# A change to a kernel

A Trainium2 kernel in raw Bass. Each change is traced through the code before it is run; then its result is given, and at the end why.

## The inputs

From the reference program:

~~~python
D_MODEL = 1024
BATCH = 1
SEQ = 256
DEPTH = 2
N_EVEN = (DEPTH + 1) // 2
N_ODD = DEPTH // 2
DEEPNORM_ALPHA = (2 * DEPTH) ** 0.25
DEEPNORM_BETA = (8 * DEPTH) ** -0.25
LN_EPS = 1e-5
RMS_EPS = 1e-6
SWA_HEADS = 8
SWA_KV_HEADS = 2
SWA_HEAD_DIM = 64
SWA_WINDOW = 128
SWA_BLOCK = 128
ROPE_DIM = SWA_HEAD_DIM // 4
ROPE_THETA = 500000.0
DN_HEADS = 4
DN_HEAD_DIM = 128
DN_CONV = 4
DN_CHUNK = 64
DN_QKV = 3 * DN_HEADS * DN_HEAD_DIM
EVEN_SPLITS = (SWA_HEADS * SWA_HEAD_DIM, SWA_KV_HEADS * SWA_HEAD_DIM, SWA_KV_HEADS * SWA_HEAD_DIM,
               DN_HEADS * DN_HEAD_DIM, DN_HEADS * DN_HEAD_DIM, DN_HEADS * DN_HEAD_DIM,
               DN_HEADS * DN_HEAD_DIM, DN_HEADS, DN_HEADS)
EVEN_PROJ = sum(EVEN_SPLITS)
MIX_WIDTH = SWA_HEADS * SWA_HEAD_DIM + DN_HEADS * DN_HEAD_DIM
SSM_D_INNER = 2 * D_MODEL
SSM_HEAD_DIM = 64
SSM_HEADS = SSM_D_INNER // SSM_HEAD_DIM
SSM_GROUPS = 4
SSM_STATE = 128
SSM_CONV = 4
SSM_CHUNK = 128
FFN_DIM = 2816
N_EXPERTS = 8
~~~

The reference program's inputs, by name, type and shape:

~~~text
x: float32 [1, 256, 1024]
ln_g: float32 [2, 2, 1024]
ln_b: float32 [2, 2, 1024]
even_w_in: float32 [1, 1024, 2824]
swa_sinks: float32 [1, 8]
dn_conv_w: float32 [1, 4, 1536]
dn_a_log: float32 [1, 4]
dn_dt_bias: float32 [1, 4]
dn_norm_w: float32 [1, 128]
even_w_out: float32 [1, 1024, 1024]
ssm_w_in: float32 [1, 1024, 5152]
ssm_conv_w: float32 [1, 4, 3072]
ssm_conv_b: float32 [1, 3072]
ssm_dt_bias: float32 [1, 32]
ssm_a_log: float32 [1, 32]
ssm_d: float32 [1, 32]
ssm_norm_w: float32 [1, 2048]
ssm_w_out: float32 [1, 2048, 1024]
ffn_w_gate: float32 [1, 1024, 2816]
ffn_w_up: float32 [1, 1024, 2816]
ffn_w_down: float32 [1, 2816, 1024]
moe_w_router: float32 [1, 1024, 8]
moe_b_router: float32 [1, 8]
moe_w_gate: float32 [1, 8, 1024, 3584]
moe_w_up: float32 [1, 8, 1024, 3584]
moe_w_down: float32 [1, 8, 3584, 1024]
~~~

## The kernel

This version passes the check below. Parts that the changes do not touch are left out, as marked.

~~~python
from contextlib import ExitStack
import numpy as np
import concourse.bass as bass
from concourse import mybir
ALU = mybir.AluOpType
ACT = mybir.ActivationFunctionType
F32 = mybir.dt.float32
BF16 = mybir.dt.bfloat16
F32R = mybir.dt.float32r
I32 = mybir.dt.int32
U32 = mybir.dt.uint32
AX = mybir.AxisListType.X
P = 128
SEQ = 256
TT = SEQ // P
D = 1024
KD = D // P
DEPTH = 2
ALPHA = (2 * DEPTH) ** 0.25
LN_EPS, RMS_EPS = 1e-5, 1e-6
# ... lines 21 to 32 left out
SI = 2048
SH, SD, SG, SN = 32, 64, 4, 128
NX = SI // P
NXBC = NX + 2 * SG
# ... lines 37 to 46 left out
RING = 4
PIECE = 2048
RAW = 7
CUT = 3
RAW_D = 6
# ... lines 52 to 68 left out
PROJ = []
# ... lines 70 to 72 left out
N2 = N1 + len(PROJ)
N_OUT = NX // 2
# ... lines 75 to 114 left out
def build(nc, dram, out, limit=99):
    with ExitStack() as ctx:
        def sb(name, shape, dt=F32):
            return ctx.enter_context(nc.sbuf_tensor(name, [P] + shape, dt))
        sems = {}
        def sem(name):
            if name not in sems:
                sems[name] = ctx.enter_context(nc.semaphore(name))
            return sems[name]
        ps = ctx.enter_context(nc.psum_tensor("ps", [P, 8, 512], F32))
# ... lines 125 to 128 left out
        ones = sb("ones", [P])
        x_tok = sb("x_tok", [TT, D])
# ... lines 131 to 150 left out
        nhalf = sb("nhalf", [TT])
        eps_rms = sb("eps_rms", [1])
# ... lines 153 to 155 left out
        raw = sb("raw", [RAW, PIECE])
        w_hi = sb("w_hi", [CUT, PIECE], F32R)
        w_lo = sb("w_lo", [CUT, PIECE], F32R)
# ... lines 159 to 166 left out
        with ExitStack() as late:
            y_hi = late.enter_context(nc.sbuf_tensor("y_hi", [P, NX, SEQ], F32R))
# ... lines 169 to 197 left out
        def ssm_nw(j):
            return pcol[:, P + CONV * NDN + j:P + CONV * NDN + j + 1]
# ... lines 200 to 209 left out
        CUT_END = RAW * PIECE + 2 * CUT * PIECE + 2 * KD * SEQ - RING * SLOT
        top = [0]
        def take(*shape, at=None):
            n = int(np.prod(shape))
            if at is not None:
                top[0] = at
            a = arena[:, top[0]:top[0] + n]
            top[0] += n
            assert top[0] <= 27200, top[0]
            if len(shape) == 2:
                a = a.rearrange("p (a b) -> p a b", b=shape[1])
            if len(shape) == 3:
                a = a.rearrange("p (a b c) -> p a b c", b=shape[1], c=shape[2])
            return a
# ... lines 224 to 250 left out
        qT = take(4, SEQ)
        s = take(AH, 384, at=0)
        kT = take(SEQ)
# ... lines 254 to 276 left out
        xdt = take(TT, SI, at=0)
        xdec = take(SI)
        Btok = take(SG * SN)
        state = take(SI)
        seg = take(2, 8, P)
        MT = take(2, 8, P)
        cb = take(8, P)
        xbcT = take(NXBC, SEQ, at=CUT_END)
# ... lines 285 to 292 stand in the diff
            return (xT_hi, xT_lo)[k.start // KD][:, k.start % KD:k.start % KD + k.stop - k.start, :]
        sz = take(TT, SH)
        sdt = take(TT, SH)
        saz = take(TT, SH)
        se2 = take(TT, SH)
        dA = take(TT, SH)
        sea = take(SH)
# ... lines 300 to 305 stand in the diff
            return ap.unsqueeze(1).to_broadcast([P, n, ap.shape[1]])
        def slot(i):
            return ring[:, i * SLOT:(i + 1) * SLOT]
        w_in0, w_out0 = dram["even_w_in"][0], dram["even_w_out"][0]
        w_in1, w_out1 = dram["ssm_w_in"][0], dram["ssm_w_out"][0]
        def cols(w, a, n):
            return w.rearrange("(k p) n -> p k n", p=P)[:, :, a:a + n]
        def rows(w, a, n):
            return w.rearrange("(k p) n -> p k n", p=P)[:, a:a + n, :]
        pieces0 = {n: cols(w_in0, B0 + 2 * P * q, 2 * P) for q, n in enumerate(N_DN)}
        for n, at, width in ((N_GATE, G0, 512), (N_Q, Q0, 512), (N_KV, K0, 256)):
# ... lines 317 to 323 stand in the diff
        d_lo_made = sem("dense_lo_made")
        d_piece_used = sem("dense_piece_used")
        def piece_size(n):
            return PIECE // 2 if isinstance(n, int) and N_KV <= n < N0 else PIECE
        def raw_before(i):
            return 16 * len(range(i, NPRE, RAW_D)) if i < RAW_D else 0
        block = ctx.enter_context(nc.Block())
        @block.sync
        def _(sp):
            sp.dma_start(x_tok[:, 0, :], dram["x"][0, 0:P, :]).then_inc(sem("x_loaded"), 16)
# ... lines 334 to 337 left out
            def unit(src, i):
                fill(slot(i)[:, :].rearrange("p (k n) -> p k n", n=D), src, loaded[i])
            wg, wu, wd = dram["ffn_w_gate"][0], dram["ffn_w_up"][0], dram["ffn_w_down"][0]
            def piece(n, i, src):
                sp.wait_ge(d_lo_made, n + 1)
                k, width = src.shape[1], src.shape[2]
                sp.dma_start(raw[:, i, 0:k * width].rearrange("p (k n) -> p k n", k=k), src).then_inc(raw_loaded[i], 16)
# ... lines 345 to 348 left out
            sp.sem_inc(d_lo_made, RAW_D)
            for n in range(N0):
                piece(n, n % RAW_D, pieces0[n])
                if n == RAW_D - 1:
# ... lines 353 to 355 left out
            sp.wait_ge(d_lo_made, RAW_D + N0)
            unit(*out_units[0])
            sp.wait_ge(d_piece_used, CUT + N0)
            unit(*out_units[1])
            if limit < 2:
# ... lines 361 to 371 left out
            piece(N1 - 1, (N1 - 1) % RAW_D, d_piece(FSTEPS - 1))
            if limit < 3:
# ... lines 374 to 383 left out
            for i in range(RAW):
                if i < RAW_D:
                    sp.wait_ge(d_lo_made, RAW_D + (NPRE - 1 - (NPRE - 1 - i) % RAW_D) + 1)
                sp.sem_inc(lo_made, 1)
            def load_piece(e, it, n, j, what, half):
# ... lines 389 to 394 left out
                sp.dma_start(raw[:, i, :].rearrange("p (k n) -> p k n", k=src.shape[1]), src).then_inc(raw_loaded[i], 16)
# ... lines 396 to 423 left out
            more = sp.value_load(over[0:1, 0:1].bitcast(I32), min_val=0, max_val=SEQ)
# ... lines 425 to 432 left out
        def _(pool):
            pool.memset(ones[:, :], 1.0).then_inc(sem("pool_set"), 1)
            pool.memset(zerob[:, :], 0.0).then_inc(sem("pool_set"), 1)
            pool.memset(nhalf[:, :], -0.5).then_inc(sem("pool_set"), 1)
# ... lines 437 to 446 left out
            small(prow_b[CONV * NDN:CONV * NDN + NX, :], dram["ssm_norm_w"][0].rearrange("(j p) -> j p", p=P))
            small(prow_b[CONV * NDN + NX:CONV * NDN + NX + NXBC, :], dram["ssm_conv_b"][0].rearrange("(j p) -> j p", p=P))
            small(prow_a[0:CONV * NXBC, :], dram["ssm_conv_w"][0].rearrange("k (j p) -> (k j) p", p=P))
# ... lines 450 to 456 left out
            pool.wait_ge(d_lo_made, RAW_D + CUT)
            small(w_dt[:, :, :], cols(w_in1, SI + NXBC * P, SH), "params_loaded")
# ... lines 459 to 463 left out
            def join(n):
                pool.wait_ge(sem("xT_lo_made"), 4 * (n + 1))
                pool.tensor_tensor(xT[:, :, :], xT_hi[:, :, :].bitcast(F32), xT_lo[:, :, :].bitcast(F32), ALU.add
                                   ).then_inc(sem("xT_joined"), 1)
            join(0)
            for n in range(2 * DEPTH):
                if n >= limit:
                    break
# ... lines 472 to 479 stand in the diff
            act.dma_start(x_tok[:, 1, :], dram["x"][0, P:2 * P, :]).then_inc(sem("x_loaded"), 16)
            def load_ln(n):
                act.wait_ge(sem("ln_done"), TT * n)
                act.dma_start(ln_gb[:, 0], dram["ln_g"][n // 2][n % 2].partition_broadcast(P)).then_inc(sem("ln_loaded"), 16)
                act.dma_start(ln_gb[:, 1], dram["ln_b"][n // 2][n % 2].partition_broadcast(P)).then_inc(sem("ln_loaded"), 16)
            def turn_high(n):
                for b in range(4):
                    t, q = b // 2, b % 2
                    act.wait_ge(sem("x_turned"), 4 * n + b + 1)
                    act.copy(xT_hi[:, 4 * q:4 * q + 4, t * P:(t + 1) * P], ps[:, b, :].rearrange("p (k t) -> p k t", k=4)
                             ).then_inc(sem("xT_hi_made"), 1)
            def dense_high(n, i, c, rounds):
                act.wait_ge(raw_loaded[i], 16 * rounds)
                act.wait_ge(d_piece_used, n + 1)
                size = piece_size(n)
                act.copy(w_hi[:, c, 0:size], raw[:, i, 0:size]).then_inc(sem("dense_hi_made"), 1)
            def turn_copies(n, quarters):
                for b in quarters:
                    t, q = b // 2, b % 2
                    act.wait_ge(sem("x_turned"), 4 * n + b + 1)
                    act.copy(xT[:, 4 * q:4 * q + 4, t * P:(t + 1) * P], ps[:, b, :].rearrange("p (k t) -> p k t", k=4)
                             ).then_inc(sem("xT_copied"), 1)
            act_step = [0]
            def link(ins):
                act_step[0] += 1
                ins.then_inc(sem("act_step"), 1)
                act.wait_ge(sem("act_step"), act_step[0])
            turn_high(0)
            for n in range(CUT):
                dense_high(n, n, n, 1)
            for m in range(N0):
                n = m + CUT
                if n < N0:
                    dense_high(n, n % RAW_D, n % CUT, n // RAW_D + 1)
# ... lines 514 to 517 left out
                if m == N_GATE + 1:
                    act.wait_ge(d_piece_used, CUT + m + 1)
# ... lines 520 to 522 left out
            act.activation(eadn[:, :], dn_al[:, :], ACT.Exp).then_inc(sem("dn_eb"), 1)
            act.wait_ge(sem("dn_z"), 1)
            act.activation(adn[:, :, :], adn[:, :, :], ACT.Exp, scale=-1.0).then_inc(sem("dn_e1"), 1)
            act.activation(ebdn[:, :, :], ba[:, :, 0:DH], ACT.Exp, scale=-1.0).then_inc(sem("dn_eb"), 1)
            act.wait_ge(sem("dn_e1"), 1)
            act.activation(e2dn[:, :, :], adn[:, :, :], ACT.Ln, bias=1.0).then_inc(sem("dn_e2"), 1)
            for b in range(4):
                act.wait_ge(sem("dn_ss"), b + 1)
                act.activation(rn[:, 512 * b:512 * b + 512], ps[:, b, :], ACT.Ln, bias=eps_rms[:, 0:1]).then_inc(sem("norm_ln"), 1)
            for b in range(4):
                act.wait_ge(sem("norm_ln"), b + 1)
                act.activation(rn[:, 512 * b:512 * b + 512], rn[:, 512 * b:512 * b + 512], ACT.Exp, scale=-0.5).then_inc(sem("dn_rn"), 1)
            act.wait_ge(sem("dn_cols"), 1)
            act.activation(dke[:, :], ddk[:, :], ACT.Exp).then_inc(sem("dn_dke"), 1)
            act.activation(egc1[:, :], ngc[:, 1, :], ACT.Exp, scale=-1.0).then_inc(sem("dn_dke"), 1)
# ... lines 538 to 542 left out
            def exponentials(n):
# ... lines 544 to 548 left out
                if n == 1:
                    act.activation(sdx[:, :, :], sdx[:, :, :], ACT.Exp).then_inc(sem("att_exp"), 1)
            def copy_p(b):
                act.wait_ge(sem("p_turned"), b + 1)
                act.copy(pT[:, 4 * b:4 * b + 4, :], ps[:, 7, :].rearrange("p (k t) -> p k t", k=4)).then_inc(sem("pT_copied_act"), 1)
            def copy_mix(b):
                act.wait_ge(sem("att_out"), b + 1)
                act.copy(mixT[:, 2 * b:2 * b + 2, :], ps[:, 6 + b, :].rearrange("p (k t) -> p k t", k=2)).then_inc(sem("mix_att"), 1)
# ... lines 557 to 572 left out
            for lv in range(1, LEVELS):
                for t in range(TT):
                    act.wait_ge(sem("inv_P"), 2 * lv + t + 1)
                    act.copy(Pm[:, t * DH:(t + 1) * DH, :], ps[:, t, :].rearrange("p (h c) -> p h c", h=DH)).then_inc(sem("inv_P_copied"), 1)
# ... lines 577 to 579 left out
            act.copy(wT[:, :, :], ps[:, 2, :].rearrange("p (h c) -> p h c", h=DH)).then_inc(sem("dn_w_copied"), 1)
            act.wait_ge(sem("dn_S"), 1)
            act.copy(S1[:, :, :], ps[:, 4, :].rearrange("p (h c) -> p h c", h=DH)).then_inc(sem("dn_S_copied"), 1)
            act.wait_ge(sem("dn_oss"), 1)
            link(act.activation(orn[:, :], oss[:, :], ACT.Ln, bias=eps_rms[:, 0:1], scale=1.0 / DD))
            act.activation(orn[:, :], orn[:, :], ACT.Exp, scale=-0.5).then_inc(sem("dn_orn"), 1)
            act.wait_ge(sem("o_turned"), 2)
            act.copy(mixT[:, 4:8, P:2 * P], ps[:, 1, :].rearrange("p (h c) -> p h c", h=DH)).then_inc(sem("mix_dn"), 1)
# ... lines 588 to 592 left out
            for n in range(N0, N0 + CUT):
                dense_high(n, n % RAW_D, n % CUT, n // RAW_D + 1)
            load_ln(1)
            turn_high(1)
            def ffn_silu(b, step):
                act.wait_ge(d_piece_used, 3 * step + (CUT + N0 + 2))
                act.activation(sg[:, b, :], ps[:, 2 * b, :], ACT.Silu).then_inc(sem("ffn_silu"), 1)
            with act.Fori(0, FSTEPS // 2) as i:
                dense_high(6 * i + (N0 + 3), 3, 0, i + (N0 // RAW_D + 1))
                ffn_silu(0, 2 * i)
                dense_high(6 * i + (N0 + 4), 4, 1, i + (N0 // RAW_D + 1))
                dense_high(6 * i + (N0 + 5), 5, 2, i + (N0 // RAW_D + 1))
                dense_high(6 * i + (N0 + 6), 0, 0, i + (N0 // RAW_D + 2))
                ffn_silu(1, 2 * i + 1)
                dense_high(6 * i + (N0 + 7), 1, 1, i + (N0 // RAW_D + 2))
                dense_high(6 * i + (N0 + 8), 2, 2, i + (N0 // RAW_D + 2))
            ffn_silu(0, FSTEPS - 1)
            if limit < 3:
# ... lines 611 to 613 left out
            for n in range(N1, N1 + CUT):
                dense_high(n, n % RAW_D, n % CUT, n // RAW_D + 1)
            load_ln(2)
            turn_high(2)
            for m, (kind, q) in enumerate(PROJ):
                n = N1 + m + CUT
                if n < N2:
                    dense_high(n, n % RAW_D, n % CUT, n // RAW_D + 1)
                if kind == 0:
                    act.wait_ge(sem("ssm_conv"), q + 1)
                    for j in (2 * q, 2 * q + 1):
                        act.activation(xbcT[:, j, :], xbcT[:, j, :], ACT.Silu, bias=ssm_cb(j)).then_inc(sem("ssm_silu"), 1)
                else:
                    act.wait_ge(d_piece_used, CUT + N1 + m + 1)
                    act.activation(zT[:, 2 * q:2 * q + 2, :], ps[:, 4 + q % 4, :].rearrange("p (k t) -> p k t", k=2), ACT.Silu
                                   ).then_inc(sem("z_silu"), 1)
            act.wait_ge(sem("ssm_z"), 1)
            link(act.activation(saz[:, :, :], saz[:, :, :], ACT.Exp, scale=-1.0))
            act.activation(se2[:, :, :], saz[:, :, :], ACT.Ln, bias=1.0).then_inc(sem("ssm_sp"), 1)
            act.wait_ge(sem("params_loaded"), 16 * 6)
            act.activation(sea[:, :], ssm_al[:, :], ACT.Exp).then_inc(sem("ssm_sp"), 1)
            act.wait_ge(sem("B_turned"), 1)
            act.copy(Btok[:, :], ps[:, 0, :]).then_inc(sem("B_copied"), 1)
            act.wait_ge(sem("ssm_cols"), 1)
            act.activation(sdec[:, :], sdd[:, :], ACT.Exp).then_inc(sem("ssm_dec"), 1)
            for t in range(TT):
                act.wait_ge(sem("cb_made"), t + 1)
                act.copy(cb[:, 4 * t:4 * t + 4, :], ps[:, 2 + t, :].rearrange("p (g c) -> p g c", g=SG)).then_inc(sem("cb_copied"), 1)
# ... lines 642 to 647 stand in the diff
                if i >= 2:
                    act.wait_ge(sem("MT_made"), i - 1)
                for r in range(8):
# ... lines 651 to 678 stand in the diff
                act.wait_ge(piece_used, count(PPE, it, (n + 1)))
                act.copy(e_hi((n + 2 * odd) % CUT_E), raw[:, i, :]).then_inc(sem("hi_made"), 1)
            if limit >= 5:
                act.wait_ge(d_piece_used, CUT + NPRE)
                cut_high(0, (0, 0), 0)
            turn_copies(3, (0, 1))
            if limit >= 5:
# ... lines 686 to 689 left out
            if limit < 5:
# ... lines 691 to 693 left out
            act.activation(g1[:, :, :], dm[:, :, :], ACT.Exp).then_inc(sem("rt_e"), 1)
            def gathered_high(it):
                for q in range(2):
                    act.wait_ge(sem("xg_made"), count(2, it, (q + 1 + FIRST)))
                    act.copy(xg_hi[:, 4 * q:4 * q + 4, :], ps[:, 2 + q, :].rearrange("p (k t) -> p k t", k=4)
# ... lines 699 to 703 left out
            def turned(it, j):
                act.wait_ge(sem("eh_turned"), count(ESTEPS, it, (j + 1)))
                act.copy(ehT_hi[:, j % 2], ps[:, 4, :].rearrange("p (k t) -> p k t", k=4)).then_inc(sem("ehT_hi_made"), 1)
            def copy_G(it):
                act.wait_ge(sem("G_turned"), count(1, it, (1 + FIRST)))
                act.copy(G[:, :, :], ps[:, 7, 0:TT * P].rearrange("p (t c) -> p t c", t=TT)).then_inc(sem("G_copied"), 1)
            def output_high(it, n):
                act.wait_ge(piece_used, count(PPE, it, (CUT_E + n + 1)))
                act.wait_ge(sem("e_scattered"), count(4, it, FIRST))
                for h in range(2):
                    act.copy(oe_hi[:, h, :], ps[:, 5 + h, :]).then_inc(sem("oe_hi_made"), 1)
# ... lines 715 to 759 left out
            more = act.value_load(over[0:1, 0:1].bitcast(I32), min_val=0, max_val=SEQ)
# ... lines 761 to 775 left out
        def _(dve):
            step = [0]
            def link(ins):
                step[0] += 1
                ins.then_inc(sem("dve_step"), 1)
                dve.wait_ge(sem("dve_step"), step[0])
            TTO, TS, STT = dve.tensor_tensor, dve.tensor_scalar, dve.scalar_tensor_tensor
            def four(ap):
                return ap.rearrange("p (k t) -> p k t", k=4)
            def turn_copies(n):
                dve.wait_ge(sem("x_turned"), 4 * n + 4)
                dve.tensor_copy(xT[:, 4:8, P:2 * P], four(ps[:, 3, :])).then_inc(sem("xT_copied"), 1)
            def turn_low(n):
                for b in range(4):
                    t, q = b // 2, b % 2
                    ks = slice(4 * q, 4 * q + 4)
                    dve.wait_ge(sem("xT_hi_made"), 4 * n + b + 1)
                    TTO(xT_lo[:, ks, t * P:(t + 1) * P], four(ps[:, b, :]), xT_hi[:, ks, t * P:(t + 1) * P].bitcast(F32),
                        ALU.subtract).then_inc(sem("xT_lo_made"), 1)
            def dense_low(n, i, c):
                dve.wait_ge(sem("dense_hi_made"), n + 1)
                size = piece_size(n)
                TTO(w_lo[:, c, 0:size], raw[:, i, 0:size], w_hi[:, c, 0:size].bitcast(F32), ALU.subtract).then_inc(d_lo_made, 1)
            def layer_norm(n, ready, x=x_tok, add=True):
                dve.wait_ge(sem("ln_loaded"), 32 * (n + 1) + 16)
# ... lines 801 to 807 stand in the diff
                    link(dve.bn_stats(stats[:, t, 1, :], xt[:, 512:1024]))
                    link(dve.bn_aggr(mv[:, t, :], stats[:, t, :, :].rearrange("p b s -> p (b s)")))
                    TS(mv[:, t, 1:2], mv[:, t, 1:2], LN_EPS, None, ALU.add).then_inc(sem("ln_var"), 1)
                    link(STT(xt, xt, mv[:, t, 0:1], ln_gb[:, 0, :], ALU.subtract, ALU.mult))
                    dve.wait_ge(sem("ln_rstd"), TT * n + t + 1)
                    STT(xt, xt, rstd[:, t:t + 1], ln_gb[:, 1, :], ALU.mult, ALU.add).then_inc(sem("ln_done"), 1)
            def conv(chunks, src, dst, tap):
                for j in chunks:
                    last = TS(dst(j), src(j), tap(CONV - 1, j), None, ALU.mult)
                link(last)
                for k in range(1, CONV):
                    for j in chunks:
                        last = STT(dst(j)[:, k:SEQ], src(j)[:, 0:SEQ - k], tap(CONV - 1 - k, j), dst(j)[:, k:SEQ], ALU.mult, ALU.add)
# ... lines 821 to 823 left out
            link(dve.memset(eps_rms[:, :], RMS_EPS))
            turn_low(0)
            for n in range(CUT):
                dense_low(n, n, n)
            dve.wait_ge(sem("params_turned"), 1)
            dve.wait_ge(sem("taps_loaded"), 16 * 11)
            dve.tensor_copy(pcol[:, 0:CONV * NXBC], ps[:, 7, 0:CONV * NXBC])
            dve.tensor_copy(pcol[:, P:P + 88], ps[:, 7, P:P + 88]).then_inc(sem("params_copied"), 1)
            dve.wait_ge(sem("params_copied"), 1)
            for m in range(N0):
                n = m + CUT
                if n < N0:
                    dense_low(n, n % RAW_D, n % CUT)
                if m in N_DN:
                    q = N_DN.index(m)
                    dve.wait_ge(d_piece_used, CUT + m + 1)
                    conv((2 * q, 2 * q + 1), lambda j: ps[:, (j // 2) % 4, (j % 2) * SEQ:(j % 2 + 1) * SEQ],
# ... lines 841 to 852 left out
            link(TTO(zdn[:, :, :], ba[:, :, DH:2 * DH], over_heads(dn_dtb[:, :], TT), ALU.add))
            STT(adn[:, :, :], zdn[:, :, :], -1.0, zdn[:, :, :], ALU.mult, ALU.max).then_inc(sem("dn_z"), 1)
            rn3 = rn[:, :].rearrange("p (k t) -> p k t", t=SEQ)
            dve.wait_ge(sem("dn_rn"), 2)
            STT(dnT[:, 0:4, :], dnT[:, 0:4, :], DD ** -0.5, rn3[:, 0:4, :], ALU.mult, ALU.mult).then_inc(sem("dn_qk"), 1)
# ... lines 858 to 872 left out
            TTO(x2, r4[2], r4[3], ALU.add).then_inc(sem("rope_done"), 1)
# ... lines 874 to 881 left out
            TTO(ddk[:, :], ps[:, 4, 8:12], ngc[:, 0, :], ALU.add).then_inc(sem("dn_cols"), 1)
# ... lines 883 to 909 left out
            def copy_qk(n):
# ... lines 911 to 913 left out
                else:
                    dve.tensor_copy(kT[:, :], ps[:, 6, 0:SEQ]).then_inc(sem("qT_copied"), 1)
# ... lines 916 to 925 left out
            def maximum():
# ... lines 927 to 931 left out
                TTO(sdx[:, :, :], nmx[:, :, :], over_heads(sinks[:, :], 2), ALU.add).then_inc(sem("att_max"), 1)
# ... lines 933 to 969 left out
            for lv in range(LEVELS):
# ... lines 971 to 975 left out
                for t in range(TT):
                    hs = slice(t * DH, (t + 1) * DH)
                    if lv == 0:
# ... lines 979 to 981 left out
                        TTO(X[:, hs, :], over_heads(ident, DH), four(ps[:, t, :]), ALU.subtract).then_inc(sem("inv_X"), 1)
# ... lines 983 to 996 left out
            TTO(vnew[:, :, :], u[:, 4:8, :], four(ps[:, 5, :]), ALU.subtract).then_inc(sem("dn_vnew"), 1)
# ... lines 998 to 1002 left out
            dve.tensor_reduce(oss[:, :], osq[:, :, :], AX, ALU.add).then_inc(sem("dn_oss"), 1)
# ... lines 1004 to 1017 left out
            def ffn_h(b, step):
                dve.wait_ge(sem("ffn_silu"), step + 1)
                dve.wait_ge(d_piece_used, 3 * step + (CUT + N0 + 2))
# ... lines 1021 to 1028 left out
            with dve.Fori(0, FSTEPS // 2) as i:
                dense_low(6 * i + (N0 + 3), 3, 0)
                ffn_h(0, 2 * i)
                dense_low(6 * i + (N0 + 4), 4, 1)
                dense_low(6 * i + (N0 + 5), 5, 2)
                dense_low(6 * i + (N0 + 6), 0, 0)
                ffn_h(1, 2 * i + 1)
                dense_low(6 * i + (N0 + 7), 1, 1)
                dense_low(6 * i + (N0 + 8), 2, 2)
            ffn_h(0, FSTEPS - 1)
            if limit >= 3:
                for n in range(N1, N1 + 2):
                    dense_low(n, n % RAW_D, n % CUT)
            layer_norm(1, [(sem("ffn_tile"), 1), (d_piece_used, CUT + N1)])
            if limit < 3:
# ... lines 1044 to 1046 left out
            dense_low(n, n % RAW_D, n % CUT)
            for m, (kind, q) in enumerate(PROJ):
                if m == DT_AT + 1:
# ... lines 1050 to 1053 left out
                    link(TTO(sz[:, :, :], ps[:, 7, 0:TT * SH].rearrange("p (t h) -> p t h", t=TT), over_heads(ssm_dtb[:, :], TT), ALU.add))
                    STT(saz[:, :, :], sz[:, :, :], -1.0, sz[:, :, :], ALU.mult, ALU.max).then_inc(sem("ssm_z"), 1)
                n = N1 + m + CUT
                if n < N2:
                    dense_low(n, n % RAW_D, n % CUT)
                if kind == 0:
                    dve.wait_ge(d_piece_used, CUT + N1 + m + 1)
                    conv((2 * q, 2 * q + 1), lambda j: ps[:, (j // 2) % 4, (j % 2) * SEQ:(j % 2 + 1) * SEQ],
                         lambda j: xbcT[:, j, :], ssm_tap).then_inc(sem("ssm_conv"), 1)
            dve.wait_ge(sem("ssm_sp"), 2)
            link(STT(sdt[:, :, :], sz[:, :, :], 0.0, se2[:, :, :], ALU.max, ALU.add))
            STT(dA[:, :, :], sdt[:, :, :], -1.0, over_heads(sea[:, :], TT), ALU.mult, ALU.mult).then_inc(sem("dA_made"), 1)
# ... lines 1066 to 1072 left out
            link(TS(nacs[:, :, :], ps[:, 1, 0:TT * SH].rearrange("p (t h) -> p t h", t=TT), -1.0, None, ALU.mult))
            TTO(sdd[:, :], ps[:, 1, 64:96], nacs[:, 0, :], ALU.add).then_inc(sem("ssm_cols"), 1)
            dve.wait_ge(sem("ssm_dec"), 1)
            TTO(xdec[:, :].rearrange("p (h d) -> p h d", d=SD), xdt[:, 0, :].rearrange("p (h d) -> p h d", d=SD),
                bc(sdec[:, :], SD), ALU.mult).then_inc(sem("xdec_made"), 1)
            def y_diag(i):
                t, g = i // SG, i % SG
                dve.wait_ge(sem("y_made"), i + 1)
                for c in range(4):
                    j = 4 * g + c
# ... lines 1083 to 1089 stand in the diff
                    dve.wait_ge(sem("y_made"), i - 1)
                TTO(MT[:, i % 2], seg[:, i % 2], over_heads(cb[:, i, :], 8), ALU.mult).then_inc(sem("MT_made"), 1)
                if i:
# ... lines 1093 to 1126 stand in the diff
                dve.wait_ge(sem("hi_made"), count(PPE, it, (n + 1)))
                TTO(e_lo(c), raw[:, n % RAW, :], e_hi(c).bitcast(F32), ALU.subtract).then_inc(lo_made, 1)
            if limit >= 5:
                cut_low(0, (0, 0), 0)
            turn_copies(3)
            if limit < 5:
                return
            def select_rows(e, it, places):
                dve.wait_ge(sem("xg_made"), count(2, it, FIRST))
                dve.wait_ge(sem("G_turned"), count(1, it, FIRST))
                for t in range(TT):
                    ins = TS(sel_rows[:, t, :], iota, places[:, t, bass.ds(e, 1)], None, ALU.is_equal)
# ... lines 1139 to 1141 left out
            link(TTO(lg[:, :, :], ps[:, 4, 0:TT * E].rearrange("p (t e) -> p t e", t=TT), over_heads(brt[:, :], TT), ALU.add))
# ... lines 1143 to 1145 left out
            TTO(dm[:, :, :], top8[:, :, 1:2], top8[:, :, 0:1], ALU.subtract).then_inc(sem("rt_dm"), 1)
            link(dve.tensor_copy(idxf[:, :, :], idx8[:, :, 0:2].bitcast(U32)))
            for t in range(TT):
                TS(oh1[:, t, :], iota8, idxf[:, t, 0:1], None, ALU.is_equal)
                link(TS(oh2[:, t, :], iota8, idxf[:, t, 1:2], None, ALU.is_equal))
            TTO(sel[:, :, :], oh1[:, :, :], oh2[:, :, :], ALU.add).then_inc(sem("sel_made"), 1)
            dve.wait_ge(sem("ranks"), 1)
            ps_rank = ps[:, 4, 32:32 + TT * E].rearrange("p (t e) -> p t e", t=TT)
            link(STT(rank[:, :, :], ps_rank, 1.0, sel[:, :, :], ALU.add, ALU.mult))
            link(TS(rank[:, :, :], rank[:, :, :], -1.0, None, ALU.add))
            select_rows(0, (0, 0), rank)
            dve.wait_ge(sem("rt_e"), 1)
            link(TS(g2[:, :, :], g1[:, :, :], 1.0, None, ALU.add))
            link(dve.reciprocal(g2[:, :, :], g2[:, :, :]))
            link(TTO(g1[:, :, :], g1[:, :, :], g2[:, :, :], ALU.mult))
            for t in range(TT):
                link(TS(comb[:, t, :], oh1[:, t, :], g2[:, t, :], None, ALU.mult))
                link(STT(comb[:, t, :], oh2[:, t, :], g1[:, t, :], comb[:, t, :], ALU.mult, ALU.add))
            cut_low(2, (0, 0), 0)
            link(TS(rank2[:, :, :], rank[:, :, :], -float(P), None, ALU.add))
            link(dve.tensor_reduce(cnt[:, :], ps[:, 4, 64:64 + E], AX, ALU.max))
            link(TS(cnt[:, :], cnt[:, :], -float(P), 0.0, ALU.add, ALU.max))
            dve.tensor_copy(over[:, :].bitcast(I32), cnt[:, :]).then_inc(sem("overflow_known"), 1)
            for t in range(TT):
                last = TS(yacc[:, t, :], x_tok[:, t, :], ALPHA, None, ALU.mult)
            last.then_inc(sem("yacc_open"), 1)
            def gathered_low(it):
                for q in range(2):
                    dve.wait_ge(sem("xg_hi_made"), count(2, it, (q + 1)))
                    hs = slice(4 * q, 4 * q + 4)
                    TTO(xg_lo[:, hs, :], four(ps[:, 2 + q, :]), xg_hi[:, hs, :].bitcast(F32), ALU.subtract).then_inc(sem("xg_lo_made"), 1)
# ... lines 1177 to 1180 left out
            def turned(it, j):
                dve.wait_ge(sem("ehT_hi_made"), count(ESTEPS, it, (j + 1)))
                TTO(ehT_lo[:, j % 2], four(ps[:, 4, :]), ehT_hi[:, j % 2].bitcast(F32), ALU.subtract).then_inc(sem("ehT_made"), 1)
            def output_low(it, h):
                dve.wait_ge(sem("oe_hi_made"), count(2, it, (h + 1)))
                TTO(oe_lo[:, h, :], ps[:, 5 + h, :], oe_hi[:, h, :].bitcast(F32), ALU.subtract).then_inc(sem("oe_lo_made"), 1)
            def add(e, it, q, bank):
                dve.wait_ge(sem("e_added"), count(4, it, FIRST))
                dve.wait_ge(sem("e_scattered"), count(4, it, (q + 1) + FIRST))
                yq = yacc[:, q // 2, 512 * (q % 2):512 * (q % 2) + 512]
                STT(yq, ps[:, bank, :], comb[:, q // 2, bass.ds(e, 1)], yq, ALU.mult, ALU.add).then_inc(sem("e_added"), 1)
# ... lines 1192 to 1260 left out
            layer_norm(3, [(sem("e_added"), 4 * E + FIRST)] * TT, x=yacc, add=False)
        @block.tensor
        def _(pe):
            mm = pe.matmul
            def turn_tile(n, t):
                if n:
                    pe.wait_ge(sem("ln_done"), TT * (n - 1) + t + 1)
                for q in range(2):
# ... lines 1269 to 1271 left out
                    last.then_inc(sem("x_turned"), 1)
# ... lines 1273 to 1279 left out
            def output_part(i, t):
                slot_ = out_units[i][1]
                pe.wait_ge(loaded[slot_], 32)
# ... lines 1283 to 1289 left out
            def three_wx(out_ap, c, k, cs, first, last_):
                whi, wlo = [w[:, c, :].rearrange("p (k n) -> p k n", k=KD)[:, k, cs] for w in (w_hi, w_lo)]
# ... lines 1292 to 1294 left out
            def columns(n, c, bank):
                pe.wait_ge(d_lo_made, n + (RAW_D + 1))
# ... lines 1297 to 1299 left out
                last.then_inc(d_piece_used, 1)
            def halves(n, width, place):
                for half in range(2):
                    c = (n + half) % CUT
                    pe.wait_ge(d_lo_made, RAW_D + n + half + 1)
                    whi, wlo = [w[:, c, 0:4 * width].rearrange("p (k n) -> p k n", k=4) for w in (w_hi, w_lo)]
                    for t in range(TT):
                        ts_ = slice(t * P, (t + 1) * P)
# ... lines 1308 to 1312 left out
                    last.then_inc(d_piece_used, 1)
            pe.wait_ge(sem("x_loaded"), 48)
            turn(0)
            pe.sem_inc(d_piece_used, CUT)
# ... lines 1317 to 1337 left out
            for b in range(4):
                pe.wait_ge(sem("dn_sq"), b + 1)
                mm(ps[:, b, :], ones[:, :], sq[:, 512 * b:512 * b + 512], start=True, stop=True).then_inc(sem("dn_ss"), 1)
            def kk_products(t):
                ts_ = slice(t * P, (t + 1) * P)
# ... lines 1343 to 1353 left out
            mm(ps[:, 4, 8:12], ones[:, :], gdn[:, 0, :], start=True, stop=True).then_inc(sem("dn_gc"), 1)
# ... lines 1355 to 1516 left out
            def ffn_down(n, c, step, close):
                pe.wait_ge(d_lo_made, n + (RAW_D + 1))
                pe.wait_ge(sem("ffn_h"), step + (1 + FIRST))
                whi, wlo = [w[:, c, :].rearrange("p (k n) -> p k n", k=2) for w in (w_hi, w_lo)]
                for t in range(TT):
                    ts_ = slice(t * P, (t + 1) * P)
                    for h in range(2):
                        cs = slice(512 * h, 512 * h + 512)
                        for k in range(2):
                            out_ap = ps[:, 4 + 2 * t + h, :]
# ... lines 1527 to 1531 left out
                last.then_inc(d_piece_used, 1)
# ... lines 1533 to 1548 left out
            for m, (kind, q) in enumerate(PROJ):
# ... lines 1550 to 1560 left out
                if kind == 1 and q >= 4:
                    pe.wait_ge(sem("z_silu"), q - 3)
                columns(n, n % CUT, (0 if kind == 0 else 4) + q % 4)
            pe.wait_ge(sem("ssm_silu"), NXBC)
            for t in range(TT):
                for q in range(4):
                    if t == 1 and q == 0:
                        pe.wait_ge(sem("z_silu"), NX // 2)
# ... lines 1569 to 1575 left out
            mm(ps[:, 1, 64:96], ones[:, :], dA[:, 0, :], start=True, stop=True).then_inc(sem("acs_made"), 1)
# ... lines 1577 to 1579 left out
            for t in range(TT):
                for g in range(SG):
                    last = mm(ps[:, 2 + t, g * P:(g + 1) * P], xbcT[:, NX + g, t * P:(t + 1) * P],
                              xbcT[:, NX + SG + g, t * P:(t + 1) * P], start=True, stop=True)
# ... lines 1584 to 1587 left out
            for g in range(SG):
                mm(ps[:, 4 + g, :], Btok[:, g * P:(g + 1) * P], xdec[:, 512 * g:512 * g + 512], start=True, stop=True
                   ).then_inc(sem("state_made"), 1)
            def acs_rows(i):
                t, g = i // SG, i % SG
# ... lines 1593 to 1599 left out
                for b in range(2):
                    bank = ps[:, 2 * (i % 2) + b, :]
                    mm(bank, identb[:, :], over_heads(maskb[:, :], 4), start=True, stop=False)
                    for r in range(4):
                        h = 8 * g + 4 * b + r
                        last = mm(bank[:, r * P:(r + 1) * P], dA[:, t, h:h + 1].to_broadcast([P, P]), tri, start=False, stop=r == 3)
                last.then_inc(sem("acs_rows"), 1)
            def y_products(i):
                t, g = i // SG, i % SG
                pe.wait_ge(sem("MT_made"), i + 1)
                if i == 0:
                    pe.wait_ge(sem("state_copied"), SG)
                if i >= 2:
                    pe.wait_ge(sem("y_added"), i - 1)
# ... lines 1614 to 1619 left out
            for i in range(TT * SG):
                if i + 1 < TT * SG:
                    acs_rows(i + 1)
                y_products(i)
            pe.wait_ge(sem("seg_made"), 8 * TT * SG)
            for q in range(4):
                b = 2 * (q % 2)
                if q >= 2:
                    pe.wait_ge(sem("yoff_added"), q - 1)
                for c in range(4):
                    j = 4 * q + c
                    mm(ps[:, b, c * P:(c + 1) * P], state[:, j * P:(j + 1) * P], xbcT[:, NX + SG + q, P:2 * P], start=True, stop=True)
                    for r in range(2):
# ... lines 1633 to 1668 stand in the diff
                turn_tile(3, t)
                if limit < 5:
                    continue
                pe.wait_ge(sem("xT_copied"), 2 * t + 2)
                token_major(ps[:, 4, t * E:(t + 1) * E], w_rt, t).then_inc(sem("logits"), 1)
            if limit < 5:
                return
# ... lines 1676 to 1678 left out
            mm(ps[:, 4, 40:40 + E], ones[:, :], sel[:, 0, :], start=False, stop=True)
            mm(ps[:, 4, 64:64 + E], ones[:, :], sel[:, 0, :], start=True, stop=False)
            mm(ps[:, 4, 64:64 + E], ones[:, :], sel[:, 1, :], start=False, stop=True).then_inc(sem("ranks"), 1)
            def gather(it):
                pe.wait_ge(sem("sel_rows_made"), count(1, it, 1))
                for q in range(2):
                    for k in range(4):
                        c = 4 * q + k
                        for t in range(TT):
                            last = mm(ps[:, 2 + q, k * P:(k + 1) * P], x_tok[:, t, c * P:(c + 1) * P], sel_rows[:, t, :],
                                      start=t == 0, stop=t == TT - 1)
                    last.then_inc(sem("xg_made"), 1)
            def three(out_ap, hi, lo, whi, wlo, start, stop):
                mm(out_ap, hi, whi, start=start, stop=False)
                mm(out_ap, hi, wlo, start=False, stop=False)
                return mm(out_ap, lo, whi, start=False, stop=stop)
            def pieces(n, odd, k):
                return [w((n + 2 * odd) % CUT_E).rearrange("p (k n) -> p k n", k=k) for w in (e_hi, e_lo)]
            def product(it, odd, j, what, n):
                if what == 0:
                    pe.wait_ge(sem("e_h"), count(ESTEPS, it, (j - 1 if 0 < j < ESTEPS else j) + FIRST))
                for half in range(PPU):
                    pe.wait_ge(lo_made, count(PPE, it, (RAW + n + half + 1)))
                    whi, wlo = pieces(n + half, odd, 4)
                    for kk in range(4):
                        k = 4 * half + kk
                        last = three(ps[:, 2 * side(j) + what, :], xg_hi[:, k, :], xg_lo[:, k, :], whi[:, kk, :], wlo[:, kk, :],
# ... lines 1706 to 1713 left out
            def down(it, odd, j, n):
# ... lines 1715 to 1717 left out
                for half in range(PPU):
                    pe.wait_ge(lo_made, count(PPE, it, (RAW + n + half + 1)))
                    whi, wlo = pieces(n + half, odd, 2)
                    for cc in range(2):
                        c = 2 * half + cc
                        for h in range(2):
                            cs = slice(512 * h, 512 * h + 512)
# ... lines 1725 to 1821 left out
~~~

## The check

Each version is built for the chip and then run in the instruction-level simulator with its race detector on. The run must end, and the outputs must be finite and agree with the reference within bounds. A version can fail by a data race, a semaphore race, a deadlock, NaN or inf, wrong values, a read of memory that it has not written, or a refusal by the build. The simulator fills memory that was never written with NaN and refuses most reads of bytes that still belong to an earlier tile.

## Change 1, to the kernel above

~~~diff
--- before.py
+++ after.py
@@ -285,8 +285,8 @@
         zT = take(NX, SEQ)
         er = take(2, 512)
         yo = take(2, 512)
-        ysq = xbcT[:, NX:NXBC, :].rearrange("p (a b) t -> p a (b t)", a=2)
-        yrn = er.rearrange("p a b -> p (a b)").rearrange("p (g t) -> p g t", g=SG)
+        ysq = [raw[:, RAW - 1, 0:1024], raw[:, RAW - 1, 1024:2048]] + [
+            xbcT[:, NX + SG * i:NX + SG * i + SG, :].rearrange("p k t -> p (k t)") for i in range(2)]
         def y_lo(k):
             if isinstance(k, int):
                 return (xT_hi, xT_lo)[k // KD][:, k % KD, :]
@@ -300,6 +300,12 @@
         nacs = take(TT, SH)
         sdd = take(SH)
         sdec = take(SH)
+        ymean = take(TT * SG)
+        yrn = take(TT * SG)
+        def y_bank(g):
+            return 4 - 4 * (g % 2)
+        def out_c(n):
+            return (n - N2) % CUT
         def bc(ap, n):
             return ap.unsqueeze(2).to_broadcast([P, ap.shape[1], n])
         def over_heads(ap, n):
@@ -317,7 +323,7 @@
             for half in range(2):
                 pieces0[n + half] = cols(w_in0, at, width)[:, 4 * half:4 * half + 4, :]
         out_units = [(rows(w_out0, 4 * i, 4), 2 + i) for i in range(2)]
-        loaded = [sem(f"slot{i}_loaded") for i in range(RING)]
+        loaded = {i: sem(f"slot{i}_loaded") for _, i in out_units}
         raw_loaded = [sem(f"raw{i}_loaded") for i in range(RAW)]
         lo_made = sem("lo_made")
         piece_used = sem("piece_used")
@@ -472,8 +478,10 @@
                 for t in range(TT):
                     pool.wait_ge(sem("ln_var"), TT * n + t + 1)
                     pool.tensor_tensor(rstd[:, t:t + 1], mv[:, t, 1:2], nhalf[:, t:t + 1], ALU.pow).then_inc(sem("ln_rstd"), 1)
-                if n == 1 and limit > 2:
+                if n == 1 and limit > 3:
                     join(2)
+                    pool.wait_ge(sem("y_mean"), 1)
+                    pool.tensor_tensor(yrn[:, :], ymean[:, :], nhalf[:, 0:1].to_broadcast([P, TT * SG]), ALU.pow).then_inc(sem("y_rn"), 1)
         @block.scalar
         def _(act):
             act.dma_start(const[:, 0:P], dram["shape_consts"][:, 0:P]).then_inc(sem("x_loaded"), 16)
@@ -642,6 +650,9 @@
             for g in range(SG):
                 act.wait_ge(sem("state_made"), g + 1)
                 act.copy(state[:, 512 * g:512 * g + 512], ps[:, 4 + g, :]).then_inc(sem("state_copied"), 1)
+            dense_high(N2, N2 % RAW_D, out_c(N2), N2 // RAW_D + 1)
+            act.wait_ge(sem("x_turned"), 4 * 3)
+            act.activation(x_tok[:, :, :], x_tok[:, :, :], ACT.Copy, scale=ALPHA)
             for i in range(TT * SG):
                 t, g = i // SG, i % SG
                 act.wait_ge(sem("acs_rows"), i + 1)
@@ -651,28 +662,33 @@
                     h = 8 * g + r
                     act.activation(seg[:, i % 2, r, :], ps[:, 2 * (i % 2) + r // 4, (r % 4) * P:(r % 4 + 1) * P], ACT.Exp,
                                    bias=nacs[:, t, h:h + 1]).then_inc(sem("seg_made"), 1)
-            for q in range(4):
+            def offset_decay(q):
                 act.wait_ge(sem("yoff_made"), q + 1)
                 if q >= 2:
                     act.wait_ge(sem("yoff_added"), q - 1)
                 act.activation(er[:, q % 2, :], ps[:, 1 + 2 * (q % 2), :], ACT.Exp).then_inc(sem("er_made"), 1)
-            dense_high(N2, N2 % RAW_D, N2 % CUT, N2 // RAW_D + 1)
-            act.wait_ge(sem("yoff_added"), 4)
+            def y_high(g):
+                act.wait_ge(sem("y_gated"), g + 1)
+                for j in range(4 * g, 4 * g + 4):
+                    last = act.activation(y_hi[:, j, :], xbcT[:, j, :], ACT.Copy, scale=ssm_nw(j))
+                last.then_inc(sem("y_hi_made"), 1)
+            def out_high(n):
+                dense_high(n, n % RAW_D, out_c(n), n // RAW_D + 1)
+            offset_decay(0)
+            offset_decay(1)
+            y_high(0)
+            offset_decay(2)
+            y_high(1)
+            out_high(N2 + 1)
+            offset_decay(3)
+            y_high(2)
+            y_high(3)
             for g in range(SG):
-                act.wait_ge(sem("y_ss"), g + 1)
-                act.activation(yrn[:, g, :], ps[:, 4 + g, 0:SEQ], ACT.Ln, bias=eps_rms[:, 0:1], scale=1.0 / (SI // SG)
-                               ).then_inc(sem("norm_ln"), 1)
-            for g in range(SG):
-                act.wait_ge(sem("norm_ln"), 4 + g + 1)
-                act.activation(yrn[:, g, :], yrn[:, g, :], ACT.Exp, scale=-0.5).then_inc(sem("y_rn"), 1)
-            for g in range(SG):
-                act.wait_ge(sem("y_full"), g + 1)
-                act.copy(y_hi[:, 4 * g:4 * g + 4, :], xbcT[:, 4 * g:4 * g + 4, :]).then_inc(sem("y_hi_made"), 1)
-                if g < CUT - 1:
-                    n = N2 + g + 1
-                    dense_high(n, n % RAW_D, n % CUT, n // RAW_D + 1)
+                act.activation(ysq[g], xbcT[:, 4 * g:4 * g + 4, :].rearrange("p k t -> p (k t)"), ACT.Square).then_inc(sem("ysq_made"), 1)
+                if g == 0:
+                    out_high(N2 + 2)
             for n in range(N2 + CUT, NPRE):
-                dense_high(n, n % RAW_D, n % CUT, n // RAW_D + 1)
+                out_high(n)
             def cut_high(n, it, odd):
                 i = n % RAW
                 act.wait_ge(raw_loaded[i], count(16 * (PPE // RAW), it, (16 * (n // RAW + 1) + raw_before(i))))
@@ -801,7 +817,9 @@
                 for t in range(TT):
                     xt = x[:, t, :]
                     dve.wait_ge(*ready[t])
-                    if add:
+                    if n == 2:
+                        link(group_add(SG - 1, t))
+                    elif add:
                         halves = xt.rearrange("p (b n) -> p b n", b=2)
                         link(STT(halves, halves, ALPHA, ps[:, 4 + 2 * t:6 + 2 * t, :], ALU.mult, ALU.add))
                     dve.bn_stats(stats[:, t, 0, :], xt[:, 0:512])
@@ -1083,7 +1101,17 @@
                     yj = xbcT[:, j, t * P:(t + 1) * P]
                     last = STT(yj, yj, dcol[:, j:j + 1], ps[:, 4 + i % 2, c * P:(c + 1) * P], ALU.mult, ALU.add)
                 last.then_inc(sem("y_added"), 1)
+                if t == 0:
+                    dve.wait_ge(sem("y_added"), i + 1)
+                    dve.wait_ge(sem("z_silu"), NX // 2)
+                    gated(g, 0)
+            def gated(g, t):
+                yg = xbcT[:, 4 * g:4 * g + 4, t * P:(t + 1) * P]
+                link(TTO(yg, yg, zT[:, 4 * g:4 * g + 4, t * P:(t + 1) * P], ALU.mult))
             for i in range(TT * SG):
+                if i == 2:
+                    dve.wait_ge(sem("state_made"), SG)
+                    dense_low(N2, N2 % RAW_D, out_c(N2))
                 dve.wait_ge(sem("seg_made"), 8 * (i + 1))
                 dve.wait_ge(sem("cb_copied"), TT)
                 if i >= 2:
@@ -1093,34 +1121,55 @@
                     y_diag(i - 1)
             y_diag(TT * SG - 1)
             dve.wait_ge(sem("y_added"), TT * SG)
-            for q in range(4):
+            def offset_add(q):
                 dve.wait_ge(sem("er_made"), q + 1)
                 link(TTO(yo[:, q % 2, :], er[:, q % 2, :], ps[:, 2 * (q % 2), :], ALU.mult))
                 yq = xbcT[:, 4 * q:4 * q + 4, P:2 * P]
                 TTO(yq, yq, four(yo[:, q % 2, :]), ALU.add).then_inc(sem("yoff_added"), 1)
-            dve.wait_ge(sem("yoff_added"), 4)
-            dve.wait_ge(sem("z_silu"), NX // 2)
-            for g in range(SG):
-                yg = xbcT[:, 4 * g:4 * g + 4, :]
-                link(TTO(yg, yg, zT[:, 4 * g:4 * g + 4, :], ALU.mult))
-                if g >= 2:
-                    dve.wait_ge(sem("y_ss"), g - 1)
-                TTO(ysq[:, g % 2, :].rearrange("p (k t) -> p k t", k=4), yg, yg, ALU.mult).then_inc(sem("ysq_made"), 1)
-            dense_low(N2, N2 % RAW_D, N2 % CUT)
-            for g in range(SG):
-                dve.wait_ge(sem("y_rn"), g + 1)
+                dve.wait_ge(sem("yoff_added"), q + 1)
+                yq = xbcT[:, 4 * q:4 * q + 4, P:2 * P]
+                TTO(yq, yq, zT[:, 4 * q:4 * q + 4, P:2 * P], ALU.mult).then_inc(sem("y_gated"), 1)
+            def y_low(g):
+                dve.wait_ge(sem("y_hi_made"), g + 1)
                 for j in range(4 * g, 4 * g + 4):
-                    last = STT(xbcT[:, j, :], xbcT[:, j, :], ssm_nw(j), yrn[:, g, :], ALU.mult, ALU.mult)
-                last.then_inc(sem("y_full"), 1)
-            for g in range(SG):
-                ks = slice(4 * g, 4 * g + 4)
-                dve.wait_ge(sem("y_hi_made"), g + 1)
-                TTO(y_lo(ks), xbcT[:, ks, :], y_hi[:, ks, :].bitcast(F32), ALU.subtract).then_inc(sem("y_ready"), 1)
-                if g < CUT - 1:
-                    n = N2 + g + 1
-                    dense_low(n, n % RAW_D, n % CUT)
+                    last = STT(y_lo(j), xbcT[:, j, :], ssm_nw(j), y_hi[:, j, :].bitcast(F32), ALU.mult, ALU.subtract)
+                last.then_inc(sem("y_ready"), 1)
+            def out_low(n):
+                dense_low(n, n % RAW_D, out_c(n))
+            def group_add(g, t):
+                xt = x_tok[:, t, :].rearrange("p (b n) -> p b n", b=2)
+                b = y_bank(g) + 2 * t
+                return STT(xt, ps[:, b:b + 2, :], yrn[:, SG * t + g:SG * t + g + 1], xt, ALU.mult, ALU.add)
+            offset_add(0)
+            offset_add(1)
+            y_low(0)
+            offset_add(2)
+            offset_add(3)
+            y_low(1)
+            out_low(N2 + 1)
+            y_low(2)
+            y_low(3)
+            out_low(N2 + 2)
+            dve.wait_ge(sem("y_ss"), 1)
+            TS(ymean[:, :], ps[:, 0, 0:TT * SG], 1.0 / (SI // SG), RMS_EPS, ALU.mult, ALU.add).then_inc(sem("y_mean"), 1)
             for n in range(N2 + CUT, NPRE):
-                dense_low(n, n % RAW_D, n % CUT)
+                out_low(n)
+                g = (n - N2 - CUT - 1) // 2
+                if n - N2 - CUT - 1 == 2 * g and g >= 0:
+                    if g == 0:
+                        dve.wait_ge(sem("y_rn"), 1)
+                    else:
+                        dve.wait_ge(sem("y_summed"), g)
+                    dve.wait_ge(d_piece_used, CUT + N2 + 2 * g + 2)
+                    for t in range(TT):
+                        last = group_add(g, t)
+                    last.then_inc(sem("y_summed"), 1)
+            dve.wait_ge(d_piece_used, CUT + N2 + 6)
+            dve.wait_ge(sem("y_summed"), 2)
+            for t in range(TT):
+                last = group_add(2, t)
+            last.then_inc(sem("y_summed"), 1)
+            dve.wait_ge(sem("y_summed"), 3)
             layer_norm(2, [(sem("out_tile"), 2), (d_piece_used, CUT + NPRE)])
             def cut_low(n, it, odd):
                 c = (n + 2 * odd) % CUT_E
@@ -1633,36 +1682,43 @@
                         last = mm(ps[64 * r:64 * r + 64, b + 1, c * P:(c + 1) * P], dA[:, 1, 2 * j + r:2 * j + r + 1].to_broadcast([P, SD]),
                                   tri, start=True, stop=True)
                 last.then_inc(sem("yoff_made"), 1)
-            for g in range(SG):
-                pe.wait_ge(sem("ysq_made"), g + 1)
-                if g == 0:
-                    pe.wait_ge(sem("y_added"), TT * SG)
-                for c in range(4):
-                    last = mm(ps[:, 4 + g, 0:SEQ], ones[:, :], ysq[:, g % 2, c * SEQ:(c + 1) * SEQ], start=c == 0, stop=c == 3)
-                last.then_inc(sem("y_ss"), 1)
-            pe.wait_ge(sem("y_rn"), SG)
             def y_out(i, t):
-                n = N2 + i
-                pe.wait_ge(sem("y_ready"), i // 2 + 1)
+                n, g = N2 + i, i // 2
+                pe.wait_ge(sem("y_ready"), g + 1)
                 pe.wait_ge(d_lo_made, RAW_D + n + 1)
-                whi, wlo = [w[:, n % CUT, :].rearrange("p (k n) -> p k n", k=2) for w in (w_hi, w_lo)]
+                whi, wlo = [w[:, out_c(n), :].rearrange("p (k n) -> p k n", k=2) for w in (w_hi, w_lo)]
                 ts_ = slice(t * P, (t + 1) * P)
                 for h in range(2):
                     cs = slice(512 * h, 512 * h + 512)
-                    out_ap = ps[:, 4 + 2 * t + h, :]
+                    out_ap = ps[:, y_bank(g) + 2 * t + h, :]
                     for kk in range(2):
                         k = 2 * i + kk
-                        mm(out_ap, y_hi[:, k, ts_], whi[:, kk, cs], start=k == 0, stop=False)
+                        mm(out_ap, y_hi[:, k, ts_], whi[:, kk, cs], start=k % 4 == 0, stop=False)
                         mm(out_ap, y_hi[:, k, ts_], wlo[:, kk, cs], start=False, stop=False)
-                        last = mm(out_ap, y_lo(k)[:, ts_], whi[:, kk, cs], start=False, stop=k == NX - 1)
+                        last = mm(out_ap, y_lo(k)[:, ts_], whi[:, kk, cs], start=False, stop=k % 4 == 3)
                 return last
-            for i in range(N_OUT - CUT):
-                y_out(i, 0)
-                y_out(i, 1).then_inc(d_piece_used, 1)
-            for i in range(N_OUT - CUT, N_OUT):
+            pe.wait_ge(sem("y_added"), TT * SG)
+            for g in range(SG):
+                if g == 1:
+                    pe.wait_ge(sem("yoff_added"), 4)
+                    pe.wait_ge(sem("ysq_made"), SG)
+                    for t in range(TT):
+                        for q in range(SG):
+                            for c in range(4):
+                                last = mm(ps[:, 0, SG * t + q:SG * t + q + 1], ysq[q][:, c * SEQ + t * P:c * SEQ + (t + 1) * P], ones[:, 0:1],
+                                          start=c == 0, stop=c == 3)
+                    last.then_inc(sem("y_ss"), 1)
+                    pe.wait_ge(sem("y_mean"), 1)
+                if g >= 2:
+                    pe.wait_ge(sem("y_summed"), g - 1)
+                if g < SG - 1:
+                    for i in (2 * g, 2 * g + 1):
+                        y_out(i, 0)
+                        y_out(i, 1).then_inc(d_piece_used, 1)
+            for i in (N_OUT - 2, N_OUT - 1):
                 last = y_out(i, 0)
             last.then_inc(sem("out_tile"), 1)
-            for i in range(N_OUT - CUT, N_OUT):
+            for i in (N_OUT - 2, N_OUT - 1):
                 y_out(i, 1).then_inc(d_piece_used, 1)
             pe.sem_inc(piece_used, CUT_E)
             for t in range(TT):
~~~

### Trace

1. The hunks in order.
- Views: `ysq` becomes four [P,1024] pieces (two halves of raw[6], and xbcT chunks 16..19 and 20..23); `yrn` leaves `er`.
- Arena: adds `ymean`, `yrn` (8 words each), `y_bank`, `out_c`.
- `loaded` becomes a dict with keys 2 and 3.
- Pool: the `join(2)` condition becomes `limit > 3`; adds a wait on `y_mean` and a pow into `yrn`.
- ACT: earlier `dense_high(N2)`; x_tok is scaled by ALPHA; `offset_decay`, `y_high`, squares and `out_high` are reordered.
- `layer_norm`: n == 2 uses `group_add(3, t)`.
- DVE: gating per tile, `dense_low(N2)` at i == 2, `offset_add`, `y_low`, `ymean`, `group_add`.
- PE: token-wise sums of squares in bank 0; per-group output in banks 4..7 or 0..3.

2. Space. From `at=CUT_END`: SLOT is 4*1024 from `unit`, so CUT_END = 14336+12288+4096-16384 = 14336 words. xbcT 6144 reaches 20480, zT 24576, er 25600, yo 26624, five [2,32] arrays 26944, sea 26976, nacs 27040, sdd and sdec 27104. The two new arrays end at 27120, under the asserted 27200. The seven buffers from 0 sum to 13824, below 14336. No overlap among these arena arrays.

3. Weight slots. N0 is 12 (six N_DN pieces and three pairs). The FFN loop gives 3*FSTEPS pieces, so N1 is a multiple of 3, and PROJ has 12+8 entries by its kinds; then N2%3 is 2 while `out_c(N2)` is 0. Does `dense_high(N2)` overwrite slot 0 while piece N2-2 is still read? Its own `d_piece_used` wait N2+1 covers only piece N2-3. ACT has, however, just passed `state_made` 4, which PE increments after every `columns` call, and the Trainium skill (TensorE page) says matmuls complete in program order. DVE writes w_lo slot 0 only after its own `dve.wait_ge(sem("state_made"), SG)`. Pieces N2+1 and N2+2 come later still. From N2+3 the wait n+1 means piece n-3 used, which is the same `out_c` slot. Closed.

4. raw[6] as `ysq[0]` and `ysq[1]`. Dense pieces use n % RAW_D, hence 0..5, and `raw_before(6)` is 0, so no dense load touches it. Could an expert load arrive early, given that SP does not wait for i = 6? The loop first handles i = 0..5, whose waits cover the last six pieces, NPRE-1 among them, in `d_lo_made`. `dense_low(NPRE-1)` stands after `dve.wait_ge(sem("y_ss"), 1)`, and y_ss follows PE's reads of all ysq. The load follows those increments in SP program order. Closed by that chain.

5. `ysq[2]` and `ysq[3]` overwrite B and C chunks. B is last read by the cb products and B transposes, before `state_made`. C is read by the yoff products; ACT squares only after `offset_decay(3)`, which waits `yoff_made` 4. Closed.

6. x_tok scaling carries no increment. Readers before it: PE turns 0..2 give 4*3 = 12 `x_turned`, which ACT awaits. Reader after it: `group_add(0)` waits `y_rn`, from Pool after `y_mean`, after `y_ss`, after `ysq_made` 4, ACT instructions after the scaling. The Trainium skill's PSUM page gives ScalarE a strict FIFO queue, so later increments cover it. Layer norm 2 drops its own ALPHA through the `n == 2` branch, so alpha is applied once.

7. Gating. In `y_diag(i)` for i = 0..3, DVE waits its own `y_added` i+1, then `z_silu` 8, and multiplies tile 0 by zT. Tile 1 is multiplied in `offset_add` after `yoff_added` q+1. Each half of a group is gated once, and `y_gated` follows both. PE no longer needs the x chunks, since xdt was formed earlier.

8. ACT and DVE interleave. ACT: decay 0, 1, `y_high(0)` needs `y_gated` 1 from `offset_add(0)`. Decay 2 needs `yoff_made` 3; PE needs `yoff_added` 1, present. `y_high(1)` needs `offset_add(1)`. Decay 3 needs `yoff_added` 2. `y_high(2)` needs `offset_add(2)`, which DVE reaches after `y_low(0)`, needing only `y_hi_made` 1. `y_high(3)` needs `er_made` 4. No cycle. er and yo have two slots each, protected by `yoff_added` q-1 and by `link`.

9. `y_low` writes xT_hi for k < 8 and xT_lo above. Does Pool's `join(2)` still read them? Its result xT feeds the dt projection; the PE line for that is left out, but `ssm_z` on DVE reads that product in bank 7 after omitted waits, and moving `y_low` leaves it far behind that point. The other readers, `columns`, ended before `state_made`. The value xbcT*nw - y_hi matches the ACT `Copy` with pointer scale `ssm_nw(j)`; ACTIVATE takes [128,1] scales by the Trainium skill's ScalarE page.

10. PE banks. Group 0 writes 4..7: `y_added` 8 frees 4 and 5, and `state_copied` 4 at the first y product freed the state copies. At g = 1, `yoff_added` 4 frees banks 0..3, the ACT reads of 1 and 3 having preceded through `er_made`. Sums go to bank 0 columns 0..7; each `start` clears only bits, and earlier columns are complete, so data stays. PE waits `y_mean` before reusing bank 0. Group 2 waits `y_summed` 1 and group 3 waits `y_summed` 2, matching the previous owner of each bank half. `layer_norm` t = 0 reads 0 and 1 while PE writes 2 and 3. Closed.

11. Trips of DVE's final loop. N2+3 needs piece N2 used. N2+4 needs N2+1, then `group_add(0)`. N2+5 needs N2+2, used after `y_mean`, already given. N2+6 needs N2+3, then `group_add(1)` at CUT+N2+4. N2+7 needs N2+4, which PE uses after `y_summed` 1. Then CUT+N2+6 and `group_add(2)`; PE's last pieces sit in slots 0 and 1 together. g = -1 at the first trip fails the test. Increments total 8. No cycle.

12. Values. Column SG*t+q of bank 0 holds, per token, the sum over 512 channels of group q; `ymean` divides by 512 and adds eps; Pool raises to -0.5 with a broadcast `nhalf`. The weight is folded per channel before the product and the rms factor per token after it, which is algebraically the old result.

13. `limit > 3` would leave out `join(2)` at limit 3, but the default is 99. Whether an omitted line still waits for the old `y_ss` or `y_rn` counts cannot be seen. `group_add` is bound before `layer_norm(2)` runs.

14. Weighing: no fault found. The riskiest new access is the raw[6] squares against the expert load, closed by the `y_ss` wait ahead of `dense_low(NPRE-1)`; next is the slot shift, closed by `state_made`. A pass is forecast.

Verdict before the run: it passes the check (chance of passing: 84 in 100).

### Result

The version passed the check. It also gave the right result on a Trainium2 chip.

## Why change 1 passed

A near version failed with a data race:

~~~text
RaceCondition: Single-core race (core 0)
READ(x_tok) without proper synchronization with prior op WRITE(x_tok) which is DVE instruction #491, but this READ is only synchronized with DVE instructions through #489.
Prior Instruction I-4534 : DVE TensorScalarPtr wait:S[dense_piece_used]>=70 out=[dt.float32@x_tok_set:[[2048, 128], [1, 1024]]] in=[dt.float32@ps_set+2048:[[4096, 128], [1, 1024]], dt.float32@arena_set+27112:[[27200, 128], [1, 1]], dt.float32@x_tok_set:[[2048, 128], [1, 1024]]] op0=AluOpType.mult reverse0=False op1=AluOpType.add reverse1=False apply_transpose=False is_tensor_scalar_addr=False is_scalar_tensor_tensor=True is_tensor_tensor_scan=False negate_second_output=False 
[cut]
~~~

From that version to this one:

~~~diff
--- before.py
+++ after.py
@@ -1159,4 +1159,6 @@
                     if g == 0:
                         dve.wait_ge(sem("y_rn"), 1)
+                    else:
+                        dve.wait_ge(sem("y_summed"), g)
                     dve.wait_ge(d_piece_used, CUT + N2 + 2 * g + 2)
                     for t in range(TT):
~~~

The most fragile place is the sum kept in x_tok. `group_add` reads `xt` and writes it back, once per group, all on DVE. The Trainium skill's VectorE page states the rule: the DRAIN does not make a same-engine read-after-write safe, and a semaphore does.

In the passing version every link of the chain has a wait: `y_summed` 1 before `group_add(1)` through `dve.wait_ge(sem("y_summed"), g)`, `y_summed` 2 before `group_add(2)`, and `y_summed` 3 before `layer_norm(2)`.

The near version lacks the first of these. The message's prior write waits for `dense_piece_used` 70 = 3 + 65 + 2, reads bank 4 (offset 2048) and word 27112, which is `yrn[0]`: it is `group_add(0, 0)`. The reader is not named; likely it is `group_add(1, 0)`. The remaining wait there, CUT+N2+4, proves only that piece N2+3 was used. Through `d_lo_made` that orders the `dense_low` of N2+3, likely #489, but not #491.

The near version on the chip was not run. The same page measured that one intervening DVE op also removes the stale read, and other DVE ops stand between these two.

The trace in hindsight. The forecast was right. Steps 3, 10 and 11 did most of the work: with N2 = 65, slot shift, bank reuse and trip order hold as written, and step 2's layout agrees with the message's 27112.

What is missing is the accumulation itself. Step 6 orders the ACT scaling before `group_add(0)`, and step 10 uses `y_summed` only as PE's wait for banks. No step asks what orders one `group_add` after the previous on DVE, and step 14 names raw[6] as the riskiest access.

Step 9, on the dt product, and step 13, on old `y_ss` and `y_rn` counts, leaned on left-out lines; the pass settles both doubts for the simulated run.

To carry over. When a change splits one accumulation into several read-modify-write passes on VectorE, check that a wait that covers the pass before it, or an explicit drain, stands ahead of each pass; a wait on another engine's progress may cover only earlier VectorE instructions.
